# A change to a kernel

A Trainium2 kernel in raw Bass. Each change is traced through the code before it is run; then its result is given, and at the end why.

## The inputs

From the reference program:

~~~python
D_MODEL = 1024
BATCH = 1
SEQ = 512
DEPTH = 2
HEAD_DIM = 64
FOX_HEADS = (3 * D_MODEL) // (8 * HEAD_DIM)
FOX_WIDTH = FOX_HEADS * HEAD_DIM
DIFF_QK_DIM = 32
DIFF_V_DIM = 2 * DIFF_QK_DIM
DIFF_HEADS = D_MODEL // (4 * DIFF_V_DIM)
DIFF_WIDTH = DIFF_HEADS * DIFF_V_DIM
SGU_HEAD_DIM = 64
SGU_WIDTH = D_MODEL - FOX_WIDTH - DIFF_WIDTH
SGU_HEADS = SGU_WIDTH // SGU_HEAD_DIM
CHUNK = 128
Q_BLOCK = 128
IN_COLS = 3 * FOX_WIDTH + FOX_HEADS + 3 * DIFF_WIDTH + 2 * SGU_WIDTH
D_FF = 2816
ALPHA = (2 * DEPTH) ** 0.25
BETA = (8 * DEPTH) ** -0.25
LN_EPS = 1e-5
NEG_INF = -1e30
kernel_name = 'hybrid_fox_diff_sgu_macaron_deepnorm'
_drawn_inputs = setup_inputs
def setup_inputs(seed: int = 0) -> dict:
    key = jax.random.key(seed)
    ks = jax.random.split(key, 32)
    L, D, F = DEPTH, D_MODEL, D_FF
    def nrm(k, shape, scale):
        return jax.random.normal(k, shape, jnp.float32) * scale
    def gain(k, shape):
        return 1.0 + nrm(k, shape, 0.02)
    return {
        'x': nrm(ks[0], (BATCH, SEQ, D), 1.0),
        'ffn_a_w_gate': nrm(ks[1], (L, D, F), D ** -0.5),
        'ffn_a_w_up': nrm(ks[2], (L, D, F), D ** -0.5),
        'ffn_a_w_down': nrm(ks[3], (L, F, D), BETA * F ** -0.5),
        'norm_a_g': gain(ks[4], (L, D)),
        'norm_a_b': nrm(ks[5], (L, D), 0.02),
        'w_in': nrm(ks[6], (L, D, IN_COLS), D ** -0.5),
        'fox_f_bias': jax.random.uniform(ks[7], (L, FOX_HEADS), jnp.float32, 1.0, 4.0),
        'diff_lambda_q1': nrm(ks[8], (L, DIFF_QK_DIM), 0.1),
        'diff_lambda_k1': nrm(ks[9], (L, DIFF_QK_DIM), 0.1),
        'diff_lambda_q2': nrm(ks[10], (L, DIFF_QK_DIM), 0.1),
        'diff_lambda_k2': nrm(ks[11], (L, DIFF_QK_DIM), 0.1),
        'diff_norm_g': gain(ks[12], (L, DIFF_WIDTH)),
        'sgu_norm_g': gain(ks[13], (L, SGU_WIDTH)),
        'sgu_norm_b': nrm(ks[14], (L, SGU_WIDTH), 0.02),
        'sgu_w_s': nrm(ks[15], (L, SGU_HEADS, CHUNK, CHUNK), CHUNK ** -0.5),
        'sgu_b_s': 1.0 + nrm(ks[16], (L, SGU_HEADS, CHUNK), 0.1),
        'w_out': nrm(ks[17], (L, D, D), BETA * D ** -0.5),
        'norm_m_g': gain(ks[18], (L, D)),
        'norm_m_b': nrm(ks[19], (L, D), 0.02),
        'ffn_b_w_gate': nrm(ks[20], (L, D, F), D ** -0.5),
        'ffn_b_w_up': nrm(ks[21], (L, D, F), D ** -0.5),
        'ffn_b_w_down': nrm(ks[22], (L, F, D), BETA * F ** -0.5),
        'norm_b_g': gain(ks[23], (L, D)),
        'norm_b_b': nrm(ks[24], (L, D), 0.02),
    }
def setup_inputs(seed=0):
    import zlib
    import numpy as np
    out = dict(_drawn_inputs(seed))
    spreads = {}
    factors = {'diff_lambda_q1': 2.923,
     'diff_lambda_k1': 7.174,
     'diff_lambda_q2': 3.924,
     'diff_lambda_k2': 3.282,
     'diff_norm_g': 22.378,
     'sgu_norm_g': 32.903,
     'sgu_norm_b': 33.629,
     'sgu_b_s': 2.892}
    for name, (base, spread) in spreads.items():
        noise = np.random.default_rng([zlib.crc32(name.encode()), seed]).standard_normal(out[name].shape)
        drawn = base * np.exp(spread * noise) if base else spread * noise
        out[name] = __import__('jax').numpy.asarray(drawn.astype(out[name].dtype))
    for name, factor in factors.items():
        out[name] = (out[name] * factor).astype(out[name].dtype)
    return out
~~~

## The kernel

This version passes the check below. Parts that the changes do not touch are left out, as marked.

~~~python
from contextlib import ExitStack
import math
import numpy as np
import concourse.bass as bass
from concourse import mybir
ALU = mybir.AluOpType
ACT = mybir.ActivationFunctionType
F32 = mybir.dt.float32
F32R = mybir.dt.float32r
AX = mybir.AxisListType
P = 128
L = 2
D = 1024
S = 512
# ... lines 15 to 17 left out
NPAIR = F // P // 2
# ... lines 19 to 40 left out
SLOT = 2 * D
# ... lines 42 to 44 left out
D_FFN, D_WO, D_FFN2, D_ALL = (int(x) for x in np.cumsum([0, NPAIR, 1, NPAIR]))
AU_FFN2, AU_ALL = A_WO, A_ALL - 1
BU_FFN2, BU_ALL = B_WO, B_ALL - 2
PLAIN = 2
SEVENS = NPAIR - PLAIN
# ... lines 50 to 77 left out
def build(nc, x_in, a_w, b_w, d_w, gb_row, gb_col, mix_row, mix_col, ws_in, lamv, out):
    ctx = ExitStack()
    with ctx:
# ... lines 81 to 87 left out
        raw = {s: sb(f"raw{s}", [P, SLOT]) for s in "ABD"}
# ... lines 89 to 145 left out
        landed = {s: sem(f"landed_{s}") for s in "ABD"}
# ... lines 147 to 176 left out
        t_ok = sem("t_ok")
        thi_ok = sem("thi_ok")
        tlo_ok = sem("tlo_ok")
# ... lines 180 to 187 left out
        m_done = sem("m_done")
# ... lines 189 to 228 left out
        rows_put = sem("rows_put")
# ... lines 230 to 283 left out
        tsum = mix[:, 0:3 * 512]
# ... lines 285 to 311 left out
        def _(sp):
            w_in_dram = {"A": a_w, "B": b_w, "D": d_w}
            def fill(s, n):
                if isinstance(n, int) and n == 0:
                    sp.dma_start(raw[s][:, :], w_in_dram[s][0, :, :]).then_inc(landed[s], 16)
                    return
                sp.wait_ge(lo_ok[s], n + AHEAD)
                sp.dma_start(raw[s][:, :], w_in_dram[s][bass.ds(n, 1), :, :].rearrange("a p n -> (a p) n")).then_inc(landed[s], 16)
# ... lines 320 to 326 left out
            def ffn(l, f):
                a0 = l * A_ALL + (A_FFN2 if f else A_FFN)
                b0 = l * B_ALL + (B_FFN2 if f else B_FFN)
                with sp.Fori(0, NPAIR - 1) as i:
                    fill("A", a0 + i + 1)
                    fill("B", b0 + i + 1)
                    fill("D", l * D_ALL + f * D_FFN2 + i + 1)
# ... lines 334 to 344 left out
            for l in range(L):
                fill("B", l * B_ALL)
                fill("D", l * D_ALL)
                if l == 0:
                    sp.wait_ge(pos_ok, 1 + DIFF_H)
                    for b in range(BODIES):
                        for h in range(2):
                            sp.dma_start(stacks[b, h, STACK - 1:STACK, 0:2, :],
                                         vals[0:1, 0:2, 0, 0:S].bitcast(F32)).then_inc(rows_put, 16)
                            if b in DIFF_AT:
                                i = 2 * DIFF_AT.index(b) + h
                                for m in range(2):
                                    sp.dma_start(stacks[b, h, STACK - 1:STACK, 2 + m, :],
                                                 brow[32 * i:32 * i + 1, :].bitcast(F32)).then_inc(rows_put, 16)
                ffn(l, 0)
                fill("B", l * B_ALL + B_NAT)
                fill("D", l * D_ALL + D_WO)
                sp.wait_ge(tlo_ok, (2 * l + 1) * SEVENS)
# ... lines 363 to 403 left out
                fill("D", l * D_ALL + D_FFN2)
# ... lines 405 to 414 left out
        def _(pool):
# ... lines 416 to 424 left out
                            pattern=[[-1, P]], channel_multiplier=1).then_inc(ident_ok, 1)
            done(g.memset(mask, 0.0))
            done(g.memset(since[:, :], 1.0))
            for h in range(DIFF_H):
                done(g.memset(slopes[:, h:h + 1], -SLOPES[h]))
            done(g.memset(half[:, :], -0.5))
            done(g.memset(alpha[:, :], ALPHA))
            done(g.memset(eps[:, :], EPS))
            done(g.memset(mone[:, :], -1.0))
            done(g.memset(vals[0:1, 0:2, 0, 0:S].bitcast(F32), -1.0))
            done(g.memset(mv[:, :, :], 0.0))
            g.memset(rstd[:, :], 1.0).then_inc(rstd_ok, NT)
            g.memset(nmr[:, :], 0.0).then_inc(nmr_ok, NT)
            for l in range(L):
                done(g.memset(olam[:, l:l + 1], 1.0 - LAM_INIT[l]))
                done(g.memset(ilam[:, l:l + 1], LAM_INIT[l]))
            for p in range(BODIES):
                done(g.memset(qscale[:, p:p + 1], (HD // 2) ** -0.5 if p in DIFF_AT else HD ** -0.5))
            pool.wait_ge(const_ok, n)
            done(g.affine_select(out=mask, in_=mask, compare_op=ALU.is_ge, fill=NEG, base=0,
                                 pattern=[[-1, P]], channel_multiplier=1))
            done(g.affine_select(out=since[:, :], in_=since[:, :], compare_op=ALU.is_ge, fill=0.0, base=-3 * P,
                                 pattern=[[1, 7 * P]], channel_multiplier=-1))
            pool.wait_ge(const_ok, n)
            g.iota(pos, pattern=[[1, S]], base=0, channel_multiplier=0,
                   allow_small_or_imprecise_dtypes=True).then_inc(pos_ok, 1)
            assert n == CONSTS
            pool.wait_ge(pos_ok, 1)
            for h in range(DIFF_H):
                pool.wait_ge(pos_ok, 1 + h)
                g.tensor_tensor(brow[32 * h:32 * h + 1, :], pos, slopes[64:65, h:h + 1].broadcast_to([1, S]),
                                ALU.mult).then_inc(pos_ok, 1)
            pool.wait_ge(pos_ok, 1 + DIFF_H)
            def wait_here():
                g.tensor_tensor(idle[:, 1:2], eps[:, :], eps[:, :], ALU.add)
            def scale_gain(q):
                pool.wait_ge(gbr_landed, 16 * q + 16)
                for w in range(2):
                    g.tensor_tensor(gbr[:, w, :], gbr[:, w, :], alpha[:, :].broadcast_to([P, D]), ALU.mult).then_inc(rs_step, 1)
            def residual(l, j):
                q = 3 * l + j
                s0 = q * 7
                pool.wait_ge(rs_step, s0 + 2)
                pool.wait_ge(za_ok, 3 * q + 3)
                pool.wait_ge(zd_ok, q + 1)
                pool.wait_ge(x_ok, (q + 1) * 2 * NC)
                def gain(t):
                    g.tensor_tensor(res[:, t, :], nat[:, t, :], gbr[:, 0, :], ALU.mult).then_inc(rs_step, 1)
                def bias(t, k):
                    pool.wait_ge(rs_step, s0 + 2 + k)
                    g.tensor_tensor(res[:, t, :], res[:, t, :], gbr[:, 1, :], ALU.add).then_inc(res_ok, 1)
                def rest():
                    for t in range(NT):
                        bias(t, t + 1)
                    g.memset(idle[:, 2:3], 0.0).then_inc(rs_step, 1)
                if j == 1:
                    for t in range(NT):
                        gain(t)
                    return rest
                for h in (0, 2):
                    gain(h)
                    gain(h + 1)
                    bias(h, h + 1)
                    bias(h + 1, h + 2)
                g.memset(idle[:, 2:3], 0.0).then_inc(rs_step, 1)
            def root(v, out_, in_, step, k, ready, n_):
# ... lines 491 to 496 stand in the diff
                    pool.wait_ge(mv_ok, NT * q + t + 1)
                    g.tensor_tensor(ve[:, t:t + 1], mv[:, t, 1:2], eps[:, :], ALU.add).then_inc(ve_ok, 1)
                    g.tensor_tensor(nmr0[:, t:t + 1], mv[:, t, 0:1], mone[:, :], ALU.mult).then_inc(nmr_step, 1)
                    pool.wait_ge(ve_ok, NT * q + t + 1)
                    g.tensor_tensor(rstd[:, t:t + 1], ve[:, t:t + 1], half[:, 0:1], ALU.pow).then_inc(rstd_ok, 1)
                    pool.wait_ge(nmr_step, NT * q + t + 1)
                    pool.wait_ge(rstd_ok, NT * q + t + 5)
                    g.tensor_tensor(nmr[:, t:t + 1], nmr0[:, t:t + 1], rstd[:, t:t + 1], ALU.mult).then_inc(nmr_ok, 1)
            pool.wait_ge(x_landed, 16)
            wait_here()
            for l in range(L):
                if l == 0:
# ... lines 509 to 514 stand in the diff
                pool.wait_ge(ws_landed, 16 * l + 16)
                wait_here()
                g.affine_select(out=wsr, in_=wsr, compare_op=ALU.is_ge, fill=0.0, base=0,
                                pattern=[[0, SGU_H], [1, P]], channel_multiplier=-1).then_inc(ws_tri, 1)
                pool.wait_ge(gmv_ok, NT * l + NT)
                root(gve[:, :], grs[:, :], gmv[:, :, 1], gve_ok, l + 1, grs_ok, NT)
                residual_rest()
                def half_lo(s, h, ready, n, lo_done):
                    pool.wait_ge(ready, n)
                    c = slice(h * D, h * D + D)
                    g.tensor_tensor(wlo[s][:, c], raw[s][:, c], whi[s][:, c].bitcast(F32), ALU.subtract).then_inc(lo_done, 1)
                def query_half(b):
                    half_lo("A", 0, qw_hi_ok, l * BODIES + b, qw_ok)
                def key_half(b):
                    half_lo("A", 1, hi_ok["A"], l * A_ALL + A_QK + b + 1, lo_ok["A"])
                def load_stack(b, h):
                    n = l * BODIES + b + 1
                    pool.wait_ge(q_put, 16 * 12 * n)
                    pool.wait_ge(k_put, 16 * 12 * n)
                    if b:
                        G = (b - 1) * STEPS + (h + 1) * NT - 1
                        pool.wait_ge(s_done[1 if is_diff(G) else 0], count(l, G, 1 if is_diff(G) else 0))
                    else:
                        pool.wait_ge(y_done, (l * Y_ALL + Y_WO) * 8 + AHEAD)
                    for lo, hi in ((STACK - 1, STACK), (0, STACK - 1)):
                        g.dma_start(stack[h][lo:hi, :, :], stacks[b, h, lo:hi, :, :]).then_inc(stacked[h], 16)
                def norm_root(p):
                    c = slice(p * STEPS, p * STEPS + STEPS)
                    pool.wait_ge(dms_ok, l * DIFF_P + p + 1)
                    root(dve_[:, c], drs[:, c], dms[:, c], dve_ok, l * DIFF_P + p + 1, drs_ok, STEPS)
                pool.wait_ge(rows_put, 16 * 18)
                pool.wait_ge(c_put, 16 * 2 * FOX_H * (l + 1))
                load_stack(0, 0)
                load_stack(0, 1)
                query_half(1)
                key_half(1)
                query_half(2)
                key_half(2)
                for h, lo_done in enumerate((None, lo_ok["B"])):
                    pool.wait_ge(hi_ok["B"], l * B_ALL + B_WO + 1)
                    c = slice(h * D, h * D + D)
                    ins = g.tensor_tensor(wlo["B"][:, c], raw["B"][:, c], whi["B"][:, c].bitcast(F32), ALU.subtract)
                    if lo_done:
                        ins.then_inc(lo_done, 1)
                for b in range(EARLY_BODY):
                    if b - 1 in DIFF_AT:
                        norm_root(DIFF_AT.index(b - 1))
                    load_stack(b + 1, 0)
                    query_half(b + 3)
                    load_stack(b + 1, 1)
                    key_half(b + 3)
                load_stack(BODIES - 1, 0)
                load_stack(BODIES - 1, 1)
                norm_root(DIFF_P - 1)
                pool.wait_ge(s_done[0], count(l, ALL - 1, 0))
                half_lo("D", 0, hi_ok["D"], l * D_ALL + D_WO + 1, dw_ok)
                half_lo("D", 1, hi_ok["D"], l * D_ALL + D_WO + 1, lo_ok["D"])
                half_lo("B", 0, hi_ok["B"], l * B_ALL + B_WO + 2, bw_ok)
                half_lo("B", 1, hi_ok["B"], l * B_ALL + B_WO + 2, lo_ok["B"])
                pool.wait_ge(hi_ok["A"], l * A_ALL + A_FFN2 + 1)
                g.tensor_tensor(wlo["A"][:, :], raw["A"][:, :], whi["A"][:, :].bitcast(F32),
                                ALU.subtract).then_inc(lo_ok["A"], 1)
# ... lines 577 to 582 stand in the diff
            pool.wait_ge(gbr_landed, 16 * 3 * L + 16)
            pool.wait_ge(za_ok, 3 * 3 * L + 1)
            g.tensor_tensor(nat[:, 0, :], nat[:, 0, :], gbr[:, 0, :], ALU.mult).then_inc(fin_pool, 1)
            pool.wait_ge(fin_pool, 1)
            g.tensor_tensor(nat[:, 0, :], nat[:, 0, :], gbr[:, 1, :], ALU.add).then_inc(fin_pool, 1)
        @block.scalar
        def _(act):
            a = nc.scalar
            def split(s, n):
                act.wait_ge(landed[s], n * 16 + 16)
                a.activation(whi[s][:, :], raw[s][:, :], ACT.Copy).then_inc(hi_ok[s], 1)
            def split_half(n, h, step):
                if h == 0:
                    act.wait_ge(landed["A"], n * 16 + 16)
                t = slice(h * D, h * D + D)
                a.activation(whi["A"][:, t], raw["A"][:, t], ACT.Copy).then_inc(step, 1)
            def turn_z(q, b_fill, y):
                act.wait_ge(gbc_landed, 16 * q + 16)
                for h in range(2):
                    for c in range(NC):
                        act.wait_ge(turned, q * NC + h * NT + c // 2 + 1)
                        if h == 1:
                            act.wait_ge(x_ok, q * 2 * NC + c + 1)
                        b = bank[HALF_BANKS[h][c // 2]]
                        a.activation(x32[c], b[:, (c % 2) * HALF:(c % 2) * HALF + HALF], ACT.Identity, bias=gbc[:, 1, c:c + 1],
                                     scale=gbc[:, 0, c:c + 1]).then_inc(x32_ok, 1)
                    if h == 0:
                        act.wait_ge(x2_landed, 16)
                        normalise(q, (2,))
                        act.wait_ge(y_done, y * 8 + AHEAD)
                        split("B", b_fill)
            def normalise(q, tiles):
                for t in tiles:
                    act.wait_ge(nmr_ok, NT * q + t + 1)
                    a.activation(nat[:, t, :], res[:, t, :], ACT.Identity, bias=nmr[:, t:t + 1],
                                 scale=rstd[:, t:t + 1]).then_inc(za_ok, 1)
            def ffn(l, f):
                turn_z(3 * l + 2 * f, l * B_ALL + f * B_FFN2, l * Y_ALL + f * Y_FFN2)
                def pair(i, last):
                    it = l * 2 * NPAIR + f * NPAIR + i
                    n = (2 * l + f) * PLAIN + last
                    if last:
                        act.wait_ge(m_done, (2 * l + f + 1) * SEVENS * 7)
                    else:
                        act.wait_ge(y_done, (l * Y_ALL + f * Y_FFN2) * 8 + AHEAD)
                    split("D", l * D_ALL + f * D_FFN2 + i)
                    act.wait_ge(used["A"], l * AU_ALL + f * AU_FFN2 + i + 1)
                    a.activation(silu["A"], bank[0][:, :], ACT.Silu).then_inc(silu_ok["A"], 1)
                    split("A", l * A_ALL + f * A_FFN2 + i + 1)
                    act.wait_ge(h32_ok["A"], it + 1 + AHEAD)
                    a.activation(hhi["A"], h32["A"], ACT.Copy).then_inc(hhi_ok["A"], 1)
                    act.wait_ge(used["B"], l * BU_ALL + f * BU_FFN2 + i + 1)
                    for h in range(2):
                        a.activation(silu["B"][:, h * 256:h * 256 + 256], bank[2][:, h * 256:h * 256 + 256],
                                     ACT.Silu).then_inc(silu_ok["B"], 1)
                    for h in range(2):
                        act.wait_ge(h32_ok["B"], it * 2 + h + 1 + AHEAD)
                        a.activation(hhi["B"][:, h * 256:h * 256 + 256], h32["B"][:, h * 256:h * 256 + 256],
                                     ACT.Copy).then_inc(hhi_ok["B"], 1)
                    if not last:
                        split("B", l * B_ALL + f * B_FFN2 + i + 1)
                def seven(j):
                    i = j + 1
                    it = l * 2 * NPAIR + f * NPAIR + i
                    n = (2 * l + f) * SEVENS + j
                    act.wait_ge(used["A"], l * AU_ALL + f * AU_FFN2 + i + 1)
                    a.activation(silu["A"], bank[0][:, :], ACT.Silu).then_inc(silu_ok["A"], 1)
                    split("A", l * A_ALL + f * A_FFN2 + i + 1)
                    act.wait_ge(h32_ok["A"], it + 1 + AHEAD)
                    a.activation(hi7[:, A_AT["A11"], :], h32["A"][:, 0:HALF], ACT.Copy).then_inc(a1_hi, 1)
                    act.wait_ge(s3_ok, n + 1)
                    a.activation(hi7[:, A_AT["S3"], :], sums[:, S_AT["S3"], :], ACT.Copy).then_inc(a1_hi, 1)
                    act.wait_ge(t_ok, 4 * n + 2)
                    split("D", l * D_ALL + f * D_FFN2 + i)
                    act.wait_ge(t_ok, 4 * n + 4)
                    a.activation(thi, tsum, ACT.Copy).then_inc(thi_ok, 1)
                    act.wait_ge(used["B"], l * BU_ALL + f * BU_FFN2 + i + 1)
                    for h in range(2):
                        a.activation(silu["B"][:, h * HALF:h * HALF + HALF], bank[2][:, h * HALF:h * HALF + HALF],
                                     ACT.Silu).then_inc(silu_ok["B"], 1)
                    act.wait_ge(h32_ok["B"], it * 2 + 2 + AHEAD)
                    a.activation(hi7[:, A_AT["A12"]:A_AT["A22"] + 1, :],
                                 h32["B"].rearrange("p (a n) -> p a n", a=2), ACT.Copy).then_inc(a2_hi, 1)
                    act.wait_ge(s12_ok, 2 * n + 2)
                    a.activation(hi7[:, A_AT["S1"]:A_AT["S2"] + 1, :],
                                 sums[:, S_AT["S1"]:S_AT["S2"] + 1, :], ACT.Copy).then_inc(s12_hi, 1)
                    act.wait_ge(s4_ok, n + 1)
                    a.activation(hi7[:, A_AT["S4"], :], sums[:, S_AT["S4"], :], ACT.Copy).then_inc(s4_hi, 1)
                    split("B", l * B_ALL + f * B_FFN2 + i + 1)
                pair(0, False)
                with act.Fori(0, SEVENS) as j:
                    seven(j)
                pair(NPAIR - 1, True)
                normalise(3 * l + 2 * f + 1, (0, 1))
            act.wait_ge(lam_step, 2)
            a.activation(lame[:, :, :], lams[:, :, :], ACT.Exp).then_inc(lame_ok, 1)
            split("A", 0)
            for l in range(L):
                ffn(l, 0)
                turn_z(3 * l + 1, l * B_ALL + B_NAT, l * Y_ALL + Y_WO)
                def query(b):
                    act.wait_ge(q_done, l * BODIES + b + 1)
                    if b:
                        act.wait_ge(q_put, 16 * 12 * (l * BODIES + b))
                    a.activation(stage(b)[0], bank[6][:, :], ACT.Copy, scale=qscale[:, b:b + 1]).then_inc(qhi_ok, 1)
                def key(b):
                    act.wait_ge(used["A"], l * AU_ALL + A_QKS[b] + 1)
                    if b:
                        act.wait_ge(k_put, 16 * 12 * (l * BODIES + b))
                    a.activation(stage(b)[2], bank[7][:, :], ACT.Copy).then_inc(khi_ok, 1)
                def query_half(b):
                    if b > 1:
                        act.wait_ge(q_done, l * BODIES + b)
                    split_half(l * A_ALL + A_QK + b, 0, qw_hi_ok)
                def key_half(b):
                    if b > 1:
                        act.wait_ge(used["A"], l * AU_ALL + A_QK + b)
                    split_half(l * A_ALL + A_QK + b, 1, hi_ok["A"])
                act.wait_ge(used["A"], l * AU_ALL + A_NATS[0] + 1)
                split("A", l * A_ALL + A_QKS[0])
                for j in range(NPROJ):
                    lo, at, n_ = V_PARTS[j]
                    if j == NPROJ - 1:
                        act.wait_ge(used["A"], l * AU_ALL + A_NATS[j] + 1)
                        query_half(1)
                        key_half(1)
                    act.wait_ge(used["B"], l * BU_ALL + B_NAT + j + 1)
                    if j < NPROJ - 1:
                        split("B", l * B_ALL + B_NAT + j + 1)
                    act.wait_ge(used["A"], l * AU_ALL + A_NATS[j] + 1)
                    if j == 1:
                        split("A", l * A_ALL + A_NATS[2])
                    if j == 0:
                        act.wait_ge(rows_put, 16 * 18)
                        act.wait_ge(rs_step, (3 * l + 1) * 7 + 2 + NT)
                    for t in range(NT):
                        src = bank[t + NAT_BANK[j]]
                        if j == 0:
                            a.activation(nat[:, t, 0:SGU_W], src[:, 0:SGU_W], ACT.Gelu_apprx_tanh).then_inc(gate_ok, 1)
                        elif j == 1:
                            a.activation(nat[:, t, Y_SGU:Y_SGU + SGU_W], src[:, 0:SGU_W], ACT.Gelu_apprx_tanh)
                        a.activation(vhi[:, t, at:at + n_], src[:, lo:lo + n_], ACT.Copy).then_inc(vhi_ok, 1)
                    if j == 0:
                        act.wait_ge(ws_tri, l + 1)
# ... lines 727 to 759 left out
                def wo_half(s, n, h):
                    act.wait_ge(landed[s], n * 16 + 16)
                    c = slice(h * D, h * D + D)
                    ins = a.activation(whi[s][:, c], raw[s][:, c], ACT.Copy)
# ... lines 764 to 773 left out
                for G in range(ALL):
# ... lines 775 to 787 left out
                    if b == BODIES - 1:
                        if k in LATE_TURNS:
                            y_hi(LATE_TURNS[k])
                        if k in (NT, NT + 1):
                            act.wait_ge(s_done[0], count(l, ALL - STEPS + NT - 1, 0))
                            wo_half("D", l * D_ALL + D_WO, k - NT)
# ... lines 794 to 803 left out
        def _(pe):
# ... lines 805 to 868 left out
            def down(l, f, i, only=range(8)):
                n = (2 * l + f) * PLAIN + (i > 0)
                if only[0] == 0 and i:
                    pe.wait_ge(m_free, (2 * l + f + 1) * SEVENS * 7 + AHEAD)
                pe.wait_ge(lo_ok["D"], l * D_ALL + f * D_FFN2 + i + 1 + AHEAD)
# ... lines 874 to 878 left out
            def seventh(n, d, k):
# ... lines 880 to 883 left out
                if k == 1:
                    pe.wait_ge(tlo_ok, n + 1)
# ... lines 886 to 900 left out
                ins.then_inc(m_done, 1)
# ... lines 902 to 916 left out
            def late_weights(l, n):
                pe.wait_ge(yt_ok, l * NC + len(EARLY) + n + 1)
                ready, at = [(dw_ok, l + 1), (lo_ok["D"], l * D_ALL + D_WO + 1 + AHEAD),
# ... lines 920 to 928 left out
            def ffn(l, f):
# ... lines 930 to 955 left out
                with pe.Fori(0, SEVENS) as j:
                    gate_up("B", j + 1)
                    gate_up("A", j + 2, between=lambda k: seventh((2 * l + f) * SEVENS + j,
                                                                  l * D_ALL + f * D_FFN2 + j + 1, k))
# ... lines 960 to 1172 left out
        def _(dve):
# ... lines 1174 to 1176 left out
            def split(s, n):
                dve.wait_ge(hi_ok[s], n + 1)
                v.tensor_tensor(wlo[s][:, :], raw[s][:, :], f32(whi[s][:, :]), ALU.subtract).then_inc(lo_ok[s], 1)
            def half_chunk(q, h, c):
# ... lines 1181 to 1185 left out
                if c >= 1:
                    dve.wait_ge(xhi_ok, n)
                    v.tensor_tensor(xlo[:, c - 1, t], x32[c - 1], f32(xhi[:, c - 1, t]), ALU.subtract).then_inc(x_ok, 1)
            def turn(q, b_fill, begun):
                for h in range(2):
                    for c in range(begun if h == 0 else 0, NC + 1):
                        half_chunk(q, h, c)
                        if h == 0 and c == (5 if begun else 4):
# ... lines 1194 to 1196 left out
                            v.tensor_scalar(nat[:, last, :], res[:, last, :], mv[:, last, 0:1], rstd[:, last:last + 1],
                                            ALU.subtract, ALU.mult).then_inc(zd_ok, 1)
# ... lines 1199 to 1202 left out
                r = res[:, t, hf * 512:hf * 512 + 512]
                v.scalar_tensor_tensor(out=r, in0=bank[b][:, :], scalar=scale, in1=r,
                                       op0=ALU.mult, op1=ALU.add).then_inc(step, 1)
            def add(y, o, scale):
                dve.wait_ge(y_done, y * 8 + o + 1 + AHEAD)
                accumulate(o, (LATE_BANK[o] if y % Y_ALL == Y_WO else 4 + o % 4) if isinstance(y, int) else 4 + o % 4, scale, y_free)
            def add_outputs(y, scale, tiles):
                dve.wait_ge(y_free, y * 8 + 4)
                for o in range(8):
                    if o % 2 == 0:
                        dve.wait_ge(res_ok, tiles + o // 2 + 1)
                    add(y, o, scale)
            def last_outputs(l, j, y, scale):
                q = 3 * l + j
                dve.wait_ge(y_free, y * 8 + 4)
                def stats(o):
                    t, hf = divmod(o, 2)
                    dve.wait_ge(y_free, y * 8 + 4 + o + 1)
                    v.bn_stats(st[:, t, hf, :], res[:, t, hf * 512:hf * 512 + 512]).then_inc(st_ok, 1)
                    if hf == 1:
                        dve.wait_ge(st_ok, q * 8 + o + 1)
                        wait_here(6 + t)
                        v.bn_aggr(mv[:, t, :], st[:, t, :, :].rearrange("p a n -> p (a n)")).then_inc(mv_ok, 1)
                for o in range(4):
                    add(y, o, scale)
                    if o >= 1:
                        stats(o - 1)
                stats(3)
                ends = (l, j) == (L - 1, 2)
                late = 8 if ends else 8 - HELD
                for o in range(4, late):
                    add(y, o, scale)
                    if o >= 5:
                        stats(o - 1)
                if not ends:
                    stats(late - 1)
                    half_chunk(q + 1, 0, 0)
                    half_chunk(q + 1, 0, 1)
                    for o in range(late, 8):
                        add(y, o, scale)
                        half_chunk(q + 1, 0, 2 + o - late)
                    for c in range(2 + HELD, 4):
                        half_chunk(q + 1, 0, c)
                    for o in range(late, 8):
                        stats(o)
                else:
                    stats(7)
            def ffn(l, f):
                turn(3 * l + 2 * f, l * B_ALL + f * B_FFN2, 4 if l + f else 0)
                def pair(i):
                    it = l * 2 * NPAIR + f * NPAIR + i
                    n = (2 * l + f) * PLAIN + (i > 0)
                    split("D", l * D_ALL + f * D_FFN2 + i)
                    dve.wait_ge(silu_ok["A"], it + 1)
                    v.tensor_tensor(h32["A"], silu["A"], bank[1][:, :], ALU.mult).then_inc(h32_ok["A"], 1)
                    split("A", l * A_ALL + f * A_FFN2 + i + 1)
                    dve.wait_ge(hhi_ok["A"], n + 1 + AHEAD)
                    v.tensor_tensor(hlo["A"], h32["A"], f32(hhi["A"]), ALU.subtract).then_inc(h_ok["A"], 1)
                    if i:
                        fold(4)
                    for h in range(2):
                        t = slice(h * 256, h * 256 + 256)
                        dve.wait_ge(silu_ok["B"], it * 2 + h + 1)
                        v.tensor_tensor(h32["B"][:, t], silu["B"][:, t], bank[3][:, t], ALU.mult).then_inc(h32_ok["B"], 1)
                    for h in range(2):
# ... lines 1268 to 1285 stand in the diff
                    to = res[:, t:t + 2, c:c + 512] if k >= 4 else sum_q[k]
                    v.scalar_tensor_tensor(out=to, in0=psum[:, 4 + k % 2 * 2:6 + k % 2 * 2, :], scalar=0.5 * sign, in1=to,
                                           op0=ALU.mult, op1=ALU.add).then_inc(m_free, 1)
                def fold(k):
                    q = 2 * l + f
                    c11, c21 = res[:, 0:2, 0:512], res[:, 2:4, 0:512]
                    c12, c22 = res[:, 0:2, 512:1024], res[:, 2:4, 512:1024]
                    m1, m5, m6, m7 = sum_q[0], sum_q[2], sum_q[3], sum_q[1]
                    def add_to(y, x, after=None):
                        if after is not None:
                            dve.wait_ge(fold_ok, q * 8 + after)
                        v.tensor_tensor(y, y, x, ALU.add).then_inc(fold_ok, 1)
                    if k == 0:
                        dve.wait_ge(m_free, (q + 1) * SEVENS * 7 - 3 + AHEAD)
                        add_to(m6, m1)
                    elif k == 1:
                        add_to(m7, m6, 1)
                    elif k == 2:
                        add_to(m6, m5)
                    elif k == 3:
                        dve.wait_ge(m_free, (q + 1) * SEVENS * 7 - 1 + AHEAD)
                        add_to(c21, m7, 2)
                    else:
                        add_to(m7, m5)
                        dve.wait_ge(m_free, (q + 1) * SEVENS * 7 + AHEAD)
                        add_to(c12, m6, 3)
                        add_to(c22, m7, 5)
                        add_to(c11, m1)
                def seven(j, more=True):
                    i = j + 1
                    it = l * 2 * NPAIR + f * NPAIR + i
                    n = (2 * l + f) * SEVENS + j
                    d = l * D_ALL + f * D_FFN2 + i
                    a11, a21, a12, a22 = (h32[s][:, h * HALF:h * HALF + HALF] for s in "AB" for h in range(2))
                    s1, s2, s3, s4 = (sums[:, S_AT[k], :] for k in ("S1", "S2", "S3", "S4"))
                    def low(k, raw_, n_=1):
                        c = slice(A_AT[k], A_AT[k] + n_)
                        return v.tensor_tensor(lo7[:, c, :], raw_, f32(hi7[:, c, :]), ALU.subtract)
                    dve.wait_ge(silu_ok["A"], it + 1)
                    v.tensor_tensor(h32["A"], silu["A"], bank[1][:, :], ALU.mult).then_inc(h32_ok["A"], 1)
                    dve.wait_ge(h32_ok["A"], it + 1 + AHEAD)
                    v.tensor_tensor(s3, a11, a21, ALU.subtract).then_inc(s3_ok, 1)
                    split("A", l * A_ALL + f * A_FFN2 + i + 1)
                    dve.wait_ge(a1_hi, 2 * n + 2)
                    low("A11", a11.rearrange("p (a n) -> p a n", a=1))
                    low("S3", sums[:, S_AT["S3"]:S_AT["S3"] + 1, :]).then_inc(a1_lo, 1)
                    split("D", d)
                    dve.wait_ge(thi_ok, n + 1)
                    v.tensor_tensor(tlo, tsum, f32(thi), ALU.subtract).then_inc(tlo_ok, 1)
                    for h in range(2):
                        t = slice(h * HALF, h * HALF + HALF)
                        dve.wait_ge(silu_ok["B"], it * 2 + h + 1)
                        v.tensor_tensor(h32["B"][:, t], silu["B"][:, t], bank[3][:, t], ALU.mult).then_inc(h32_ok["B"], 1)
                    dve.wait_ge(h32_ok["B"], it * 2 + 2 + AHEAD)
                    v.tensor_tensor(s1, a21, a22, ALU.add).then_inc(s12_ok, 1)
                    dve.wait_ge(s12_ok, 2 * n + 1)
                    v.tensor_tensor(s2, s1, a11, ALU.subtract).then_inc(s12_ok, 1)
                    dve.wait_ge(s12_ok, 2 * n + 2)
                    v.tensor_tensor(s4, a12, s2, ALU.subtract).then_inc(s4_ok, 1)
                    dve.wait_ge(s12_hi, n + 1)
                    low("S1", sums[:, S_AT["S1"]:S_AT["S2"] + 1, :], 2).then_inc(s12_lo, 1)
                    gather(n, 0)
                    dve.wait_ge(a2_hi, n + 1)
                    low("A12", h32["B"].rearrange("p (a n) -> p a n", a=2), 2).then_inc(a2_lo, 1)
# ... lines 1350 to 1360 stand in the diff
                        if not more:
                            fold(k - 4)
                        gather(n, k)
                    if not more:
                        fold(3)
# ... lines 1366 to 1375 stand in the diff
                seven(SEVENS - 1, False)
                pair(NPAIR - 1)
                last_outputs(l, 2 * f, l * Y_ALL + f * Y_FFN2 + 1, 0.5)
            def wait_here(i):
                v.memset(idle[0:1, i:i + 1], 0.0)
            for b in range(4):
                v.memset(free[0:1, b:b + 1], 0.0).then_inc(y_free, 1)
            for b in range(2):
                v.memset(free[0:1, 4 + b:5 + b], 0.0).then_inc(za_ok, 1)
            counted_ahead = [y_ok, lo_ok["A"], lo_ok["B"], lo_ok["D"], y_done, h32_ok["A"], h32_ok["B"], hhi_ok["A"],
                             hhi_ok["B"], nat_free["A"], nat_free["B"], pv_done, o_ok, m_free]
            for b, counted in enumerate(counted_ahead):
                v.memset(ahead[0:1, b:b + 1], 0.0).then_inc(counted, AHEAD)
            dve.wait_ge(lam_landed, 16)
            v.tensor_tensor(lamp[:, :, :, 0, :], lamp[:, :, :, 0, :], lamp[:, :, :, 1, :], ALU.mult).then_inc(lam_step, 1)
            dve.wait_ge(lam_step, 1)
            v.tensor_reduce(lams[:, :, :], lamp[:, :, :, 0, :], AX.X, ALU.add).then_inc(lam_step, 1)
            dve.wait_ge(lame_ok, 1)
            v.tensor_tensor(nlam[:, :], lame[:, :, 1], lame[:, :, 0], ALU.subtract).then_inc(lam_step, 1)
            dve.wait_ge(lam_step, 3)
            dve.wait_ge(const_ok, CONSTS)
            v.tensor_tensor(nlam[:, :], nlam[:, :], ilam[:, :], ALU.subtract).then_inc(lam_step, 1)
            split("A", 0)
            v.tensor_copy(maskr[:, :], mask)
            v.tensor_copy(identr[:, :], ident[:, :])
            dve.wait_ge(pos_ok, 1 + DIFF_H)
            dve.wait_ge(lam_step, 4)
            for l in range(L):
                ffn(l, 0)
                turn(3 * l + 1, l * B_ALL + B_NAT, 4)
                dve.wait_ge(mix_landed, l * 32 + 32)
                v.tensor_copy(nlam1[:, :], nlam[:, bass.ds(l, 1)]).then_inc(nlam1_ok, 1)
                v.tensor_scalar(diff_g, diff_g, olam[:, bass.ds(l, 1)], None, ALU.mult).then_inc(dgs_ok, 1)
                split("A", l * A_ALL + A_QKS[0])
                split("B", l * B_ALL + B_NAT + 1)
                def query(b):
                    dve.wait_ge(qhi_ok, l * BODIES + b + 1)
                    v.scalar_tensor_tensor(out=stage(b)[1], in0=bank[6][:, :], scalar=qscale[:, b:b + 1],
                                           in1=f32(stage(b)[0]), op0=ALU.mult, op1=ALU.subtract).then_inc(qk_ok, 1)
                def key(b):
                    dve.wait_ge(khi_ok, l * BODIES + b + 1)
                    v.tensor_tensor(stage(b)[3], bank[7][:, :], f32(stage(b)[2]), ALU.subtract).then_inc(qk_ok, 1)
                def values(j):
                    lo, at, n_ = V_PARTS[j]
                    for t in range(NT):
                        src = bank[t + NAT_BANK[j]]
                        dve.wait_ge(vhi_ok, l * 3 * NT + j * NT + t + 1)
                        if j == 0:
                            v.tensor_tensor(flog[:, t, :], src[:, F_AT:F_AT + FOX_H], f_bias, ALU.add).then_inc(f_ok, 1)
                        v.tensor_tensor(vlo[:, t, at:at + n_], src[:, lo:lo + n_], f32(vhi[:, t, at:at + n_]),
                                        ALU.subtract).then_inc(nat_free["AAB"[j]], 1)
                values(0)
                dve.wait_ge(f_ok, l * NT + NT)
                v.scalar_tensor_tensor(out=fneg[:, :, :], in0=flog[:, :, :], scalar=-1.0, in1=flog[:, :, :],
                                       op0=ALU.mult, op1=ALU.min).then_inc(fneg_ok, 1)
                dve.wait_ge(gate_ok, l * NT + NT)
                for t in range(NT):
                    v.bn_stats(gst[:, t, :], nat[:, t, 0:SGU_W]).then_inc(gst_ok, 1)
                query(0)
                dve.wait_ge(gst_ok, l * NT + NT)
                wait_here(4)
                for t in range(NT):
                    v.bn_aggr(gmv[:, t, :], gst[:, t, :]).then_inc(gmv_ok, 1)
                dve.wait_ge(wshi_ok, l + 1)
                v.tensor_tensor(wslo, wsr, f32(wshi), ALU.subtract).then_inc(wslo_ok, 1)
                split("A", l * A_ALL + A_NATS[1])
                key(0)
                dve.wait_ge(fln_ok, l + 1)
                v.scalar_tensor_tensor(out=lf[:, :, :], in0=flog[:, :, :], scalar=0.0, in1=fln[:, :, :],
                                       op0=ALU.min, op1=ALU.subtract).then_inc(lf_ok, 1)
                dve.wait_ge(grs_ok, l + 1)
                for t in range(NT):
                    v.tensor_scalar(nat[:, t, 0:SGU_W], nat[:, t, 0:SGU_W], gmv[:, t, 0:1], grs[:, t:t + 1],
                                    ALU.subtract, ALU.mult).then_inc(gn_ok, 1)
# ... lines 1450 to 1456 left out
                v.tensor_tensor(glo, nat[:, :, 0:SGU_W], f32(ghi), ALU.subtract).then_inc(glo_ok, 1)
                dve.wait_ge(chi_ok, l + 1)
                v.tensor_tensor(brow[32:32 + FOX_H, :], bank[4][0:FOX_H, :], f32(brow[0:FOX_H, :]),
                                ALU.subtract).then_inc(c_ok, 1)
# ... lines 1461 to 1471 left out
                def y_lo(i):
# ... lines 1473 to 1475 left out
                    v.tensor_tensor(xlo[:, c, :], bank[b][:, :], f32(xhi[:, c, :]), ALU.subtract).then_inc(yt_ok, 1)
# ... lines 1477 to 1529 left out
                def p_lo(G):
                    w_ = (G % NT + 1) * P
                    dve.wait_ge(pthi_ok, l * ALL + G + 1)
                    v.tensor_tensor(ptlo[G % 2][:, 0:w_], bank[4 + G % 2][:, 0:w_], f32(pthi[G % 2][:, 0:w_]),
                                    ALU.subtract).then_inc(pt_ok, 1)
# ... lines 1535 to 1585 left out
            for n, t in enumerate((1, 2, 3)):
# ... lines 1587 to 1589 left out
                v.scalar_tensor_tensor(out=nat[:, t, :], in0=res[:, t, :], scalar=mv[:, t, 0:1], in1=gbr[:, 0, :],
                                       op0=ALU.subtract, op1=ALU.mult).then_inc(fin_step, 1)
# ... lines 1592 to 1654 left out
~~~

## The check

Each version is built for the chip and then run in the instruction-level simulator with its race detector on. The run must end, and the outputs must be finite and agree with the reference within bounds. A version can fail by a data race, a semaphore race, a deadlock, NaN or inf, wrong values, a read of memory that it has not written, or a refusal by the build. The simulator fills memory that was never written with NaN and refuses most reads of bytes that still belong to an earlier tile. The race detector takes semaphore waits and drains, with what follows from them, as order. Queue order serves between TensorE's matmuls and transposes, except in the row-tile case below; on another engine it does not order a compute instruction's write after an earlier compute instruction's read, whatever the distance. It also counts as data races, when nothing orders them, two engines on one PSUM bank and 32-partition quadrant, reads included; two matmuls from different row tiles of one tiling mode into one bank and quadrant; and two Pool instructions in which different Q7 cores both read or both write the same 16 partitions, the cores being counted from each operand's start partition. A wait on an engine's compute instruction covers its earlier compute instructions. Most reads of SBUF or PSUM bytes last written under another tensor's name are refused, padding included.

## Change 1, to the kernel above

~~~diff
--- before.py
+++ after.py
@@ -491,6 +491,23 @@
                 g.tensor_tensor(v, in_, eps[:, :].broadcast_to([P, n_]), ALU.add).then_inc(step, 1)
                 pool.wait_ge(step, k)
                 g.tensor_tensor(out_, v, half[:, 0:n_], ALU.pow).then_inc(ready, 1)
+            def weight_sums(n, d):
+                b12, b11, b21, b22 = (raw["D"][:, i * 512:i * 512 + 512] for i in range(4))
+                t2, t3, t4 = (tsum[:, i * 512:i * 512 + 512] for i in range(3))
+                pool.wait_ge(landed["D"], d * 16 + 16)
+                g.tensor_tensor(t3, b22, b12, ALU.subtract).then_inc(t_ok, 1)
+                g.tensor_tensor(b12, b12, b11, ALU.subtract).then_inc(t_ok, 1)
+                pool.wait_ge(t_ok, 4 * n + 2)
+                g.tensor_tensor(t2, b22, b12, ALU.subtract).then_inc(t_ok, 1)
+                pool.wait_ge(t_ok, 4 * n + 3)
+                g.tensor_tensor(t4, t2, b21, ALU.subtract).then_inc(t_ok, 1)
+            def all_weight_sums(l, f):
+                n, d = (2 * l + f) * SEVENS, l * D_ALL + f * D_FFN2 + 1
+                weight_sums(n, d)
+                with pool.Fori(1, SEVENS) as j:
+                    pool.wait_ge(tlo_ok, n + j)
+                    pool.wait_ge(m_done, (n + j) * 7 - 4)
+                    weight_sums(n + j, d + j)
             def norm(l, j):
                 q = 3 * l + j
                 for t in range(NT):
@@ -509,6 +526,7 @@
                     scale_gain(0)
                 residual(l, 0)
                 g.memset(nat[:, :, :], 0.0).then_inc(q_zero, 1)
+                all_weight_sums(l, 0)
                 scale_gain(3 * l + 1)
                 norm(l, 0)
                 residual_rest = residual(l, 1)
@@ -577,6 +595,7 @@
                 norm(l, 1)
                 residual(l, 2)
                 g.memset(nat[:, :, :], 0.0).then_inc(q_zero, 1)
+                all_weight_sums(l, 1)
                 if l < L - 1:
                     scale_gain(3 * l + 3)
                 norm(l, 2)
@@ -1268,18 +1287,6 @@
                         t = slice(h * 256, h * 256 + 256)
                         dve.wait_ge(hhi_ok["B"], n * 2 + h + 1 + AHEAD)
                         v.tensor_tensor(hlo["B"][:, t], h32["B"][:, t], f32(hhi["B"][:, t]), ALU.subtract).then_inc(h_ok["B"], 1)
-                def weight_sums(n, d, k):
-                    b12, b11, b21, b22 = (raw["D"][:, i * 512:i * 512 + 512] for i in range(4))
-                    t2, t3, t4 = (tsum[:, i * 512:i * 512 + 512] for i in range(3))
-                    if k == 0:
-                        dve.wait_ge(landed["D"], d * 16 + 16)
-                        v.tensor_tensor(t3, b22, b12, ALU.subtract).then_inc(t_ok, 1)
-                        v.tensor_tensor(b12, b12, b11, ALU.subtract).then_inc(t_ok, 1)
-                    else:
-                        dve.wait_ge(t_ok, 4 * n + 2)
-                        v.tensor_tensor(t2, b22, b12, ALU.subtract).then_inc(t_ok, 1)
-                        dve.wait_ge(t_ok, 4 * n + 3)
-                        v.tensor_tensor(t4, t2, b21, ALU.subtract).then_inc(t_ok, 1)
                 def gather(n, k):
                     dve.wait_ge(m_done, n * 7 + k + 1)
                     t, c, sign = {4: (0, 0, 1), 5: (2, 0, -1), 6: (0, 512, 1)}.get(k, (0, 0, 1))
@@ -1350,11 +1357,7 @@
                     dve.wait_ge(s4_hi, n + 1)
                     low("S4", sums[:, S_AT["S4"]:S_AT["S4"] + 1, :]).then_inc(s4_lo, 1)
                     gather(n, 1)
-                    if more:
-                        weight_sums(n + 1, d + 1, 0)
                     gather(n, 2)
-                    if more:
-                        weight_sums(n + 1, d + 1, 1)
                     gather(n, 3)
                     split("B", l * B_ALL + f * B_FFN2 + i + 1)
                     for k in range(4, 7):
@@ -1366,10 +1369,6 @@
                 pair(0)
                 add_outputs(l * Y_ALL + f * Y_FFN2, 0.5, NT * (3 * l + 2 * f))
                 split("B", l * B_ALL + f * B_FFN2 + 1)
-                if (l, f) == (0, 0):
-                    dve.wait_ge(rows_put, 16 * 18)
-                for k in range(2):
-                    weight_sums((2 * l + f) * SEVENS, l * D_ALL + f * D_FFN2 + 1, k)
                 dve.wait_ge(q_zero, 2 * l + f + 1)
                 with dve.Fori(0, SEVENS - 1) as j:
                     seven(j)
~~~

### Trace

1. The diff, hunk by hunk.
 - Pool gains `weight_sums(n, d)`: waits on `landed["D"]` and `t_ok`, reads and writes `raw["D"]`, writes `tsum` (`mix[:, 0:1536]`), and increments `t_ok` four times.
 - Pool gains `all_weight_sums(l, f)`: a first trip, then a `Fori` with waits on `tlo_ok` and `m_done`.
 - `all_weight_sums(l, 0)` follows the `q_zero` memset of `residual(l, 0)`.
 - `all_weight_sums(l, 1)` follows the one of `residual(l, 2)`.
 - VectorE loses its `weight_sums`.
 - VectorE's `seven` loses the two calls for `n + 1`.
 - VectorE loses the two first calls and `dve.wait_ge(rows_put, 16 * 18)`.

2. Constants. F is 2816, so `NPAIR` = 2816/128/2 = 11 and `SEVENS` = 9. Each FFN uses nine sets of sums, n = 0..8 for (0,0), 9..17 for (0,1), and so on. Pool makes one set before the loop and j = 1..8 inside it, nine in all. `t_ok` reaches 4 per set, so ACT's `4 * n + 2` and `4 * n + 4` still count correctly. For n = 0, `landed["D"]` ≥ 32, the second D fill, which is d = 1. The counts agree.

3. Operand legality. All operands are SBUF fp32 on 128 partitions, the output is SBUF, and the ops are `subtract`, a form Pool already uses in `half_lo`. No PSUM is touched. Every instruction starts at partition 0, so each Q7 core keeps its own 16 partitions. Legal.

4. Can Pool stall the FFN? Ahead of `weight_sums`, its waits for trip j are `tlo_ok` ≥ n + j and `m_done` ≥ (n + j)·7 − 4. For j = 1, n = 0 that is `tlo_ok` ≥ 1 and `m_done` ≥ 3; for j = 4, 4 and 24; for j = 8, 8 and 52. All come from the previous seven, which needs only the sums of the previous set. `seven(j - 1)` never needs set j. Pool's later `norm(l, 0)` waits on `mv_ok`, produced at the FFN's end, and the `res_ok` that `add_outputs` needs comes from the residual before the new call. No cycle appears.

5. Does trip j overwrite `tsum` while it is still read? The printed readers on other engines are ACT's `a.activation(thi, tsum, ACT.Copy)` and VectorE's `v.tensor_tensor(tlo, tsum, f32(thi), ...)`. `tlo_ok` ≥ n + j follows both reads for set n + j − 1, since VectorE waits `thi_ok` first. The `m_done` threshold equals the old `gather(n, 2)` one, (n + j − 1)·7 + 3. Closed by `pool.wait_ge(tlo_ok, n + j)`.

6. Does ACT split D before b12 is final? ACT waits `t_ok` ≥ 4n + 2, which both t3 and the in-place b12 have incremented. Pool then only reads `raw["D"]` for t2 and t4. The two ACT and Pool reads may overlap harmlessly.

7. What holds back the refill of `raw["D"]` while Pool reads it for t2 and t4? The SP's `fill` waits only `sp.wait_ge(lo_ok[s], n + AHEAD)`. In the FFN loop, `fill("D", ... + i + 1)` overwrites the tile of index i.
 - Formerly t2 and t4 stood on VectorE ahead of `split("D", d)`, whose `lo_ok["D"]` increment therefore covered them.
 - Now take n = 0, d = 1. Pool: t3 (`t_ok` 1), b12 (2), wait 2, t2 (3), wait 3, t4 (4). t4 reads b21, which is `raw["D"][:, 1024:1536]`, and t2 reads b22 and b12.
 - ACT: `act.wait_ge(t_ok, 4 * n + 2)`, that is 2, then `split("D", 1)`, giving `hi_ok["D"]` = 2.
 - VectorE: `split("D", 1)` waits `hi_ok["D"]` ≥ 2 and increments `lo_ok["D"]` to 2 plus `AHEAD`.
 - SP: `fill("D", 2)` waits exactly 2 + `AHEAD` and starts its DMA into all of `raw["D"]`.
 The chain passes through `t_ok` = 2 and nowhere through 3 or 4.

8. Is another path to `t_ok` = 4 met on the way? ACT's wait for `4 * n + 4` comes after its split D. VectorE's `dve.wait_ge(thi_ok, n + 1)` comes after its split D. Before it VectorE waits on `silu_ok`, `h32_ok`, `hi_ok["A"]` and `a1_hi`, none downstream of t4 of the same set. SP's preceding `fill("A", ...)` and `fill("B", ...)` wait for earlier splits; the fill of B 2 needs B 1 split, which VectorE does before `seven(0)`. So the t4 read and the DMA write are unordered. At j = 4 (n = 4, d = 5) the same holds with `t_ok` 18 against the needed 20, and at j = 8 (n = 8, d = 9) with 34 against 36. In time, two Pool subtracts usually finish before two 2048-wide splits do, but between this Pool read and this DMA write the detector takes only semaphores and drains, with what follows from them, as order.

9. The removed `rows_put` wait. SP's 18 row DMAs read `vals` and `brow`, and VectorE waited for all 18 before its first `tsum` write. Pool waits for `rows_put` only later, before `load_stack(0, 0)`. Pool's earlier waits (`x_landed`, `gbr_landed`, `rs_step`, `za_ok`, `zd_ok`, `x_ok` and `landed["D"]` among them) do not include those DMAs. A later fill's landing proves nothing about them: the Trainium skill's DMA page says completion is not FIFO per issuing engine. Whether `vals` or `brow` shares `mix` bytes is in omitted lines, so this remains a second possible race of the same kind.

10. Constants that Pool might overwrite in `res`, such as `mask`: VectorE's `tensor_copy(maskr[:, :], mask)` precedes its `zd_ok` increment, for which Pool waits in `residual`. A wait on that engine covers its earlier instructions. Closed by `pool.wait_ge(zd_ok, q + 1)`.

11. Weighing. Counts, legality and progress hold, and `tsum` reuse is guarded. The DMA refill of `raw["D"]` against Pool's t2 and t4 reads has lost its order in every FFN trip, whatever the layout of the omitted tensors. The `rows_put` hazard would also be a data race. Values would probably come out right by timing, so the forecast is a data-race report.

Verdict before the run: it fails with a data race (chance of passing: 5 in 100).

### Result

The version failed with a data race.

~~~text
RaceCondition: Single-core race (core 0)
WRITE(rawD) without proper synchronization with prior op READ(rawD) which is Pool instruction #53, but this WRITE is only synchronized with Pool instructions through #52. The current op is SDMA packets on HWDGE queue of SP (qSPDynamicHW) engines 0,1,2,3,4,5,6,7,8,9,10,11,12,13,14,15 (#31 on engine 0).
Prior Instruction I-694 :  PL TensorTensor wait:S[t_ok]>=2 out=[dt.float32@mix_set:[[1542, 128], [1, 512]]] in=[dt.float32@rawD_set+1536:[[2048, 128], [1, 512]], dt.float32@rawD_set:[[2048, 128], [1, 512]]] op=AluOpType.subtract  update:S[t_ok]++1
Current Instruction I-97 :  SP DMACopy wait:S[lo_ok_D]>=R[SP_tmp_84] out=[dt.float32@rawD_set:[[2048, 128], [1, 2048]], R64[SP_bcreg0_lo:SP_bcreg0_hi]] in=[dt.float32@in_d_w_set:R[SP_tmp_91][[2048, 128], [1, 2048]], R64[SP_bcreg0_lo:SP_bcreg0_hi]] queue=qSPDynamicHW mode=Copy oob_is_err=True cce_op=AluOpType.bypass single_packet=False ant_dge_precooked=True  update:S[landed_D]+=16
~~~

## Trying a fix

Step 7 found it. The message's Pool #53, waiting `t_ok` >= 2, is t2 of set n = 0; synchronization reaches only #52, the b12 write. ACT's split D must wait for `4 * n + 4`. Step 9's dropped `rows_put` order is restored too, ahead of the `q_zero` memset.

~~~diff
--- before.py
+++ after.py
@@ -526,4 +526,5 @@
                     scale_gain(0)
                 residual(l, 0)
+                pool.wait_ge(rows_put, 16 * 18)
                 g.memset(nat[:, :, :], 0.0).then_inc(q_zero, 1)
                 all_weight_sums(l, 0)
@@ -672,7 +673,6 @@
                     act.wait_ge(s3_ok, n + 1)
                     a.activation(hi7[:, A_AT["S3"], :], sums[:, S_AT["S3"], :], ACT.Copy).then_inc(a1_hi, 1)
-                    act.wait_ge(t_ok, 4 * n + 2)
+                    act.wait_ge(t_ok, 4 * n + 4)
                     split("D", l * D_ALL + f * D_FFN2 + i)
-                    act.wait_ge(t_ok, 4 * n + 4)
                     a.activation(thi, tsum, ACT.Copy).then_inc(thi_ok, 1)
                     act.wait_ge(used["B"], l * BU_ALL + f * BU_FFN2 + i + 1)
~~~

`lo_ok["D"]` now follows `hi_ok["D"]`, which follows `t_ok` = 4n + 4, so each refill comes after t2 and t4. Pool's sums wait on nothing downstream of that split, so no cycle appears. The `rows_put` wait precedes both Pool's sums and `q_zero`, covering VectorE as before; its 18 DMAs need only `pos_ok`, already counted. What remains is an ordering that the move lost in left-out lines, which seems less likely than a pass. Chance of passing: 83 in 100.

The patched version passed the check.

The run confirms that the race on `raw["D"]` is gone. The second hunk, on ACT, cures the fault and gives up the overlap of ACT's D split with Pool's t2 and t4. The first hunk, the `rows_put` wait, guessed at a left-out layout, was not tested alone, and adds more order than needed: Pool's `landed["D"]` wait already follows those reads. The patched version was not run on a chip.

## Why change 1 failed

The deciding rule comes from the check: between different engines only semaphore waits and drains, with what follows from them, serve as order. Before the move, all the sums stood on VectorE ahead of its D split, so the wait of the refill covered them. A chip is exposed too: the Trainium skill's architecture overview calls unsynchronised access to the same memory a real hazard, and a late Pool read would take the next tile's weights.

The trace in hindsight. Step 7 decided it, and step 8's recounts hold: 18 against 20 at n = 4, and 34 against 36 at n = 8. Its remark that Pool usually finishes first is a guess that no run shows.

Step 9 goes too far where it says that a later fill's landing proves nothing about the row DMAs. Completion is indeed not FIFO, but within one ring a later packet's write comes after an earlier packet's read. SP issues the row DMAs before the second D fill, and the message shows D's refill on all 16 engines of SP's queue. The second D fill is the same instruction of SP's loop, one trip earlier, so Pool's wait for its full count follows the row reads, whether or not `vals` or `brow` shares bytes with `mix`. The second race that steps 9 and 11 suspect on Pool's `tsum` writes is therefore not there. The patched version waits for `rows_put` as well, so its pass does not test this.

To carry over. When work that reads a DMA-filled buffer moves to another engine, follow the refill's wait back and check that it covers the last moved read, not only the last moved write.
